# A change to a kernel

A Trainium2 kernel in Tile for eight cores. Each change is traced through the code before it is run; then its result is given, and at the end why.

## The inputs

From the reference program:

~~~python
D_MODEL = 1024
BATCH = 1
SEQ = 256
DEPTH = 2
CTX_LEN = 256
GRID_W = 64
N_MOD = 9
EPS = 1e-6
D_FF = 256 * (-(-(8 * D_MODEL // 3) // 256))
SSD_HEAD_DIM = 64
SSD_HEADS = D_MODEL // SSD_HEAD_DIM
SSD_INNER = SSD_HEADS * SSD_HEAD_DIM
SSD_GROUPS = 2
SSD_STATE = 128
SSD_CONV = 5
SSD_CHUNK = 128
CONV_DIM = SSD_INNER + 2 * SSD_GROUPS * SSD_STATE
POOL_WINDOWS = (2, 4, 8, 16)
N_POOL = len(POOL_WINDOWS)
POOL_WIDTH = D_MODEL
POOL_GROUP = POOL_WIDTH // N_POOL
MIX_A_WIDTH = SSD_INNER + POOL_WIDTH
IN_A = SSD_INNER + CONV_DIM + 2 * SSD_HEADS + POOL_WIDTH
NA_HEAD_DIM = 64
NA_HEADS = D_MODEL // NA_HEAD_DIM
NA_WIDTH = NA_HEADS * NA_HEAD_DIM
WIN_ROWS = 8
WIN_COLS = 16
COL_BLOCK = 16
COL_BAND = COL_BLOCK + WIN_COLS
N_EVEN = (DEPTH + 1) // 2
N_ODD = DEPTH // 2
kernel_name = 'hybrid_ssd_pool_natten_macaron_dit'
_drawn_inputs = setup_float32
def setup_float32(seed: int = 0) -> dict:
    key = jax.random.key(0)
    ks = jax.random.split(key, 26)
    f32 = jnp.float32
    D = D_MODEL
    def nrm(k, shape, scale):
        return jax.random.normal(k, shape, f32) * scale
    dt0 = jnp.exp(jax.random.uniform(ks[14], (N_EVEN, 2, SSD_HEADS), f32, math.log(1e-3), math.log(1e-1)))
    return {
        'x': nrm(ks[0], (BATCH, SEQ, D), 1.0),
        'c': nrm(ks[1], (BATCH, D), 1.0),
        'ctx': nrm(ks[2], (BATCH, CTX_LEN, D), 1.0),
        'c_ctx': nrm(ks[3], (D,), 1.0),
        'ada_w': nrm(ks[4], (DEPTH, D, N_MOD * D), D ** -0.5),
        'ada_b': nrm(ks[5], (DEPTH, N_MOD * D), 0.02),
        'norm_g': 1.0 + nrm(ks[6], (DEPTH, 3, D), 0.1),
        'ffn_w1': nrm(ks[7], (DEPTH, 2, D, D_FF), D ** -0.5),
        'ffn_w3': nrm(ks[8], (DEPTH, 2, D, D_FF), D ** -0.5),
        'ffn_w2': nrm(ks[9], (DEPTH, 2, D_FF, D), D_FF ** -0.5),
        'ssd_in_w': nrm(ks[10], (N_EVEN, D, IN_A), D ** -0.5),
        'ssd_conv_w': nrm(ks[11], (N_EVEN, SSD_CONV, CONV_DIM), SSD_CONV ** -0.5),
        'ssd_conv_b': nrm(ks[12], (N_EVEN, CONV_DIM), 0.02),
        'ssd_dt_bias': dt0 + jnp.log(-jnp.expm1(-dt0)),
        'ssd_a_log': jnp.log(jax.random.uniform(ks[13], (N_EVEN, 2, SSD_HEADS), f32, 1.0, 16.0)),
        'ssd_d': 1.0 + nrm(ks[15], (N_EVEN, SSD_HEADS), 0.1),
        'ssd_norm_g': 1.0 + nrm(ks[16], (N_EVEN, SSD_INNER), 0.1),
        'pool_w': nrm(ks[17], (N_EVEN, N_POOL, POOL_GROUP, POOL_GROUP), POOL_GROUP ** -0.5),
        'pool_scale': 1.0 + nrm(ks[18], (N_EVEN, POOL_WIDTH), 0.1),
        'mix_a_out_w': nrm(ks[19], (N_EVEN, MIX_A_WIDTH, D), MIX_A_WIDTH ** -0.5),
        'na_qkv_w': nrm(ks[20], (N_ODD, D, 3 * NA_WIDTH), D ** -0.5),
        'na_rpb': nrm(ks[21], (N_ODD, NA_HEADS, 2 * WIN_ROWS - 1, 2 * WIN_COLS - 1), 0.2),
        'na_out_w': nrm(ks[22], (N_ODD, NA_WIDTH, D), NA_WIDTH ** -0.5),
        'final_norm_g': 1.0 + nrm(ks[23], (D,), 0.1),
    }
def setup_float32(seed=0):
    import zlib
    import numpy as np
    out = dict(_drawn_inputs(seed))
    spreads = {}
    factors = {'ssd_conv_b': 7.458, 'ssd_d': 8.0, 'na_rpb': 5.56}
    for name, (base, spread) in spreads.items():
        noise = np.random.default_rng([zlib.crc32(name.encode()), seed]).standard_normal(out[name].shape)
        drawn = base * np.exp(spread * noise) if base else spread * noise
        out[name] = __import__('jax').numpy.asarray(drawn.astype(out[name].dtype))
    for name, factor in factors.items():
        out[name] = (out[name] * factor).astype(out[name].dtype)
    return out
def setup_inputs():
    return {k: jnp.asarray(v).astype(jnp.bfloat16) for k, v in setup_float32(0).items()}
~~~

## The kernel

This version passes the check below. Parts that the changes do not touch are left out, as marked.

~~~python
import numpy as np
import ml_dtypes
import concourse.bass as bass
from concourse import mybir
BF = mybir.dt.bfloat16
F32 = mybir.dt.float32
I32 = mybir.dt.int32
OP = mybir.AluOpType
AF = mybir.ActivationFunctionType
AX = mybir.AxisListType
W8 = ("core_a", "core_b", "hbm")
EPS = 1e-6
def input_shard_spec():
    return {
        "x": (None, None, W8),
        "ctx": (None, None, W8),
        "c": (None, W8),
        "c_ctx": (W8,),
        "ada_w": (None, W8, None),
        "norm_g": (None, None, W8),
        "ffn_w1": (None, None, None, W8),
        "ffn_w3": (None, None, None, W8),
# ... lines 23 to 28 left out
def _consts():
    i = np.arange(128)
    s, l = i[:, None], i[None, :]
    NEG = -30000.0
# ... lines 33 to 48 left out
def _pool_mats():
    t = np.arange(256)
    out = np.zeros((4, 256, 256), np.float32)
    for g, w in enumerate((2, 4, 8, 16)):
        lo = np.clip(t - w // 2, 0, 255)
        hi = np.clip(t + w - 1 - w // 2, 0, 255)
        tt = t[:, None]
        out[g] = ((tt >= lo[None]) & (tt <= hi[None])) / (hi - lo + 1)[None].astype(np.float32)
        out[g] -= np.eye(256)
    return out.reshape(1024, 256).astype(ml_dtypes.bfloat16)
def kernel(tc, ins, outs):
    from contextlib import ExitStack
    with ExitStack() as es:
        _body(tc, ins, outs, es)
class _Model:
    XL = 150.0
    def __init__(self):
        self.eng = dict.fromkeys(("PE", "ACT", "DVE", "POOL"), 0.0)
        self.fin = {}
        self.by = {}
        self.use = {}
        self.dma = 0.0
        self.tick = {}
        self.table = None
        self.read = {}
    def pe_cost(self, t, cols, rows, floor):
        k = int((t + 8650.0) // 3413.333)
        def warm(j):
            return self.tick.get(j - 1, 0) >= 3060
        c = cols * (0.833 if not warm(k) else 0.513 if warm(k - 1) else 0.427)
        self.tick[k] = self.tick.get(k, 0) + cols * rows / 128.0
        return max(c, floor)
    def when(self, name, e):
        t = self.fin.get(name, 0.0)
        return t + (0.0 if e == "PE" and self.by.get(name) == "PE" else self.XL)
    def record(self, e, op, out, srcs, extra):
        n = 1
# ... lines 86 to 96 left out
        if e == "PE":
            cols = n
            if any("float32" in str(x.dtype) for x in srcs):
                cols *= 4
            t = max(t, self.read.get(out.name, -self.XL) + self.XL)
            c = self.pe_cost(t, cols, srcs[0].shape[0], 27.0 if out.shape[0] == 128 else 80.0)
        elif e == "ACT":
            c = (50 if psum else 93) + 0.836 * n
            f = {"Exp": "e", "Tanh": "e", "Silu": "s", "Softplus": "l"}.get(str(extra).split(".")[-1])
            if f and f != self.table and not (f == "e" and str(extra).endswith("Tanh") and self.table == "s"):
                self.table = f
                c += 1283
        elif e == "DVE":
            half = not psum and all("float32" not in str(x.dtype) for x in list(srcs) + [out])
            c = 64 + n * (0.6 if half and op != "scalar_tensor_tensor" else 1.04)
            if psum and op == "scalar_tensor_tensor":
                c += 60
        else:
# ... lines 115 to 118 left out
        self.by[out.name] = e
        for x in srcs:
            self.use[x.name] = max(self.use.get(x.name, 0.0), t)
            if e != "PE":
                self.read[x.name] = max(self.read.get(x.name, 0.0), t)
    def exchange(self, dst, src, ns):
        t = max(self.eng["POOL"], self.fin.get(src.name, 0.0)) + 500.0
        t = max(t, self.dma) + ns
        self.dma = t
        self.fin[dst.name] = t + 250.0
        self.by[dst.name] = "DMA"
class _Eng:
    def __init__(self, real, e, model):
        self.__dict__.update(real=real, e=e, model=model)
    def __getattr__(self, op):
        f = getattr(self.real, op)
        if op == "dma_start" or not callable(f):
            return f
        def call(*a, **kw):
            r = f(*a, **kw)
            out = kw.get("out", a[0] if a else None)
            vals = list(a[1:] if "out" not in kw else a) + [v for k, v in kw.items() if k != "out"]
            srcs = [x for x in vals if hasattr(x, "name") and hasattr(x, "space")]
            extra = a[2] if op == "activation" and len(a) > 2 else None
            self.model.record(self.e, op, out, srcs, extra)
            import sys
            print("MD", r.ins.name, self.e, self.model.eng[self.e], out.name, file=sys.stderr)
            return r
        return call
class _Sched:
    def __init__(self, model):
        self.m = model
        self.tasks = []
        self.ev = set()
        self.idle = None
    def add(self, gen, prio, *deps):
        self.tasks.append([gen, prio, deps])
    def post(self, name):
        self.ev.add(name)
    def ready(self, deps):
        t = 0.0
        for d in deps:
            if isinstance(d, str):
                if d not in self.ev:
                    return None
            elif isinstance(d, int):
# ... lines 165 to 173 left out
    def run(self):
        while self.tasks:
            now = self.m.eng["PE"]
            best = None
            for k in self.tasks:
                r = self.ready(k[2])
                if r is not None:
                    key = (max(r, now + 40.0), k[1])
                    if best is None or key < best[0]:
                        best = (key, k)
            assert best is not None, "all tasks blocked"
            k = best[1]
            if self.idle is not None and best[0][0] - now > 400.0:
                self.idle(best[0][0] - 250.0)
            try:
                y = next(k[0])
            except StopIteration:
                self.tasks.remove(k)
                continue
            k[1], k[2] = y[0], y[1:]
def _body(tc, ins, outs, es):
    nc = tc.nc
    mdl = _Model()
    V, A, T, G = [
        _Eng(x, e, mdl) for x, e in ((nc.vector, "DVE"), (nc.scalar, "ACT"), (nc.tensor, "PE"), (nc.gpsimd, "POOL"))
    ]
    S = nc.sync
    wp = es.enter_context(tc.tile_pool(name="wp", bufs=1))
    ap = es.enter_context(tc.tile_pool(name="ap", bufs=1))
    adp = es.enter_context(tc.tile_pool(name="adp", bufs=3))
    pmm = es.enter_context(tc.tile_pool(name="pmm", bufs=1, space=bass.MemoryType.PSUM))
    psm = es.enter_context(tc.tile_pool(name="psm", bufs=2, space=bass.MemoryType.PSUM))
    pyy = es.enter_context(tc.tile_pool(name="pyy", bufs=1, space=bass.MemoryType.PSUM))
    sch = _Sched(mdl)
    NMM = 5
    ring = {}
    spare = set()
    def slot(t, tag, n):
        r = ring.setdefault(tag, [])
        r.append(t.name)
        if len(r) > n:
            mdl.fin["slot" + t.name] = mdl.use.get(r[-1 - n], 0.0) + 150.0
        return t
    def W(shape, dt, name):
        return wp.tile(shape, dt, name=name, tag=name)
    def B(shape, dt, tag, bufs=1):
        return slot(ap.tile(shape, dt, name=tag, tag=tag, bufs=bufs), tag, bufs)
    banks = [None] * NMM
    def free_banks():
        return [
            (0.0 if n is None else mdl.use.get(n, 0.0), k)
            for k, n in enumerate(banks)
            if n is None or n in spare or n in mdl.read
        ]
    sch.banks = free_banks
    def PM(dt=F32):
        f = free_banks()
        assert f, "no bank to write to"
        u, k = min(f)
        t = pmm.tile([128, 512 if dt == F32 else 1024], dt, name="mm", tag=f"mm{k}")
        if banks[k] is not None:
            mdl.fin["slot" + t.name] = u + 150.0
        banks[k] = t.name
        return t
    def PS(dt=F32):
        return slot(psm.tile([128, 512 if dt == F32 else 1024], dt, name="sm", tag="sm"), "sm", 2)
    cdram = nc.inline_tensor(_consts(), name="k_consts")
    pdram = nc.inline_tensor(_pool_mats(), name="k_pool")
    xin = {"l": W([128, 2, 128], BF, "xin_l"), "c": W([128, 2, 128], BF, "xin_c")}
    cst = W([128, 8 * 128 + 64], BF, "cst")
    cid = W([128, 256], BF, "cid")
    crow = W([2, 128], BF, "crow")
    vec = W([128, 128], BF, "vec")
    vecb = W([128, 128], BF, "vecb")
    hv = W([128, 10], BF, "hv")
    w13 = {}
    w13f = {}
    w2 = {}
    for i in range(2):
        for j in range(2):
            if (i, j) != (1, 1):
# ... lines 255 to 257 left out
                w13[i, j] = t[:, 0:5632].rearrange("p (u k f) -> p u k f", u=2, k=8)
                w2[i, j] = W([128, 3, 1024], BF, f"w2_{i}{j}")
    w13[1, 1] = w13[0, 0]
    w13f[1, 1] = w13f[0, 0]
    w2[1, 1] = w2[0, 0]
    inw = W([128, 8, 644], BF, "inw")
    plm = W([128, 2, 256], BF, "plm")
    plw = W([128, 256], BF, "plw")
    outw = W([128, 3, 1024], BF, "outw")
    qkv = inw[:, :, 0:384]
    now = outw[:, 0, :]
    pT = outw[:, 1:3, :].rearrange("p h (k q) -> p h k q", k=4)
    tt = W([14, 127], BF, "tt")
    nab = W([128, 2, 2, 4, 64], BF, "nab")
# ... lines 272 to 281 left out
    for t_, ns in ((crow, 2500.0), (xin["c"], 2800.0), (cid, 3300.0), (xin["l"], 3200.0), (vec, 6500.0)):
        mdl.fin[t_.name] = ns
    hist = []
    depth = [3]
# ... lines 286 to 289 left out
    def wload(out, in_, ns):
        i = S.dma_start(out=out, in_=in_)
        if len(hist) >= depth[0]:
            tc.add_manual_dep(
                i.ins,
                hist[-depth[0]].ins.name,
                mybir.DependencyInfo(mybir.DependencyClass.Sync, mybir.DependencyReason.DATA),
                reason="pace",
            )
        for g in gate_on:
            tc.add_manual_dep(
                i.ins,
                g.ins.name,
                mybir.DependencyInfo(mybir.DependencyClass.Sync, mybir.DependencyReason.DATA),
                reason="order",
            )
        gate_on.clear()
        hist.append(i)
        t = max(dma_t[0], mdl.eng["PE"])
        if len(lf) >= depth[0]:
            t = max(t, lf[-depth[0]] + 800.0)
        dma_t[0] = t + ns * 1.15
        lf.append(dma_t[0] + 1100.0)
        mdl.fin[out.name] = lf[-1]
        if smalls:
            o, x = smalls.pop(0)
            S.dma_start(out=o, in_=x)
        return lf[-1]
    def load_ada(i, j):
        t = adp.tile([128, 3072], BF, name="ada", tag="ada")
        for h in range(2):
            e = wload(
                t[:, h * 1536 : h * 1536 + 1536],
                ins["ada_w"][i, :, j * 1024 + h * 1536 : j * 1024 + h * 1536 + 1536],
                1180,
            )
        return t, e
# ... lines 327 to 335 left out
    )
    def load_ffn(i, j, after=()):
        for h in range(2):
            for n, nm in enumerate(("ffn_w1", "ffn_w3")):
                src = ins[nm][i, j].rearrange("(k p) f -> p k f", p=128)
                if after and after[2 * h + n] is not None:
                    gate_on.append(after[2 * h + n])
                wload(w13[i, j][:, n, 4 * h : 4 * h + 4, :], src[:, 4 * h : 4 * h + 4, :], 1090)
        src = ins["ffn_w2"][i, j]
        if after:
            return
        load_w2(i, j)
    def load_w2(i, j, after=None):
        src = ins["ffn_w2"][i, j]
        if after is not None:
            gate_on.append(after)
        for k in range(2):
            wload(w2[i, j][:, k, :], src[k * 128 : k * 128 + 128, :], 760)
        wload(w2[i, j][0:96, 2, :], src[256:352, :], 570)
    est = {}
    def early_loads(after):
        dma_t[0] = 7300.0
        load_ffn(0, 0, after)
    def early_loads2():
        dma_t[0] = 14500.0
# ... lines 361 to 383 left out
        iw = ins["ssd_in_w"][0].rearrange("(k p) f -> p k f", p=128)
        wload(inw[:, :, 128:256], iw[:, :, bass.ds(pid * 128 + 1024, 128)], 1456)
        wload(inw[:, :, 256:384], iw[:, :, bass.ds(g4 * 128 + 2048, 128)], 1456)
        wload(inw[:, :, 384:512], iw[:, :, bass.ds(g4 * 128 + 2304, 128)], 1456)
        wload(inw[:, :, 640:642], iw[:, :, bass.ds(pid * 2 + 2560, 2)], 448)
        wload(inw[:, :, 642:644], iw[:, :, bass.ds(pid * 2 + 2576, 2)], 448)
        est["prep"] = dma_t[0] + 2000
        wload(inw[:, :, 0:128], iw[:, :, bass.ds(pid * 128, 128)], 1456)
        wload(inw[:, :, 512:640], iw[:, :, bass.ds(pid * 128 + 2592, 128)], 1456)
        wload(plm[:], pdram[bass.ds(g2 * 256, 256), :].rearrange("(c p) l -> p c l", p=128), 364)
        wload(plw[:], ins["pool_w"][0].rearrange("g c d -> (g c) d")[bass.ds(pid * 128, 128), :], 200)
        wload(outw[:, 0:1, :], ins["mix_a_out_w"][0][bass.ds(pid * 128, 128), :].unsqueeze(1), 760)
        for k in range(2):
            wload(
                outw[:, 1 + k : 2 + k, :],
                ins["mix_a_out_w"][0][bass.ds(g2 * 256 + (1024 + k * 128), 128), :].unsqueeze(1),
                760,
            )
        load_ffn(0, 1)
        for o, x in smalls:
            S.dma_start(out=o, in_=x)
        smalls.clear()
    ada1 = []
    def late_loads():
        depth[0] = 1
        for j in (0, 3, 6):
            ada1.append(load_ada(1, j))
        load_ffn(1, 0)
        scr = nc.dram_tensor("na_scr", [14, 64 * 127], BF)
        S.dma_start(
            out=scr[:, :].rearrange("a (q u) -> a q u", u=127),
            in_=tt[:].unsqueeze(1).to_broadcast([14, 64, 127]),
        )
        for qr in range(4):
            for h in range(2):
                e0 = 7 * h + 3 - qr
                src = scr[e0 : e0 + 4, 63 : 63 + 64 * 126].rearrange("e (q u) -> q e u", u=126)[:, :, 0:64]
                S.dma_start(out=nab[64 * (qr % 2) : 64 * (qr % 2) + 64, h, qr // 2, :, :], in_=src)
        load_ffn(1, 1)
    def na_loads():
        qw = ins["na_qkv_w"][0].rearrange("(k p) f -> p k f", p=128)
        for j in (1, 2, 0):
            wload(qkv[:, :, j * 128 : (j + 1) * 128], qw[:, :, bass.ds(pid * 128 + j * 1024, 128)], 1456)
        wload(now, ins["na_out_w"][0], 760)
    def cc(n):
        return cst[:, n * 128 : (n + 1) * 128]
    U, L, GT, LT, MF, MB = [cc(n) for n in range(1, 7)]
    ID, ONE = cid[:, 0:128], cid[:, 128:256]
    TRI = (U, L)
    MASK = (MF, MB)
    DEC = (GT, LT)
    xdtp = {s: W([128, 2, 2, 256], BF, f"xdtp_{s}") for s in "cl"}
    hpd = {(s, c): W([128, 2, 256], BF, f"hpd_{s}{c}") for s in "cl" for c in range(2)}
    xpad = {(s, m): W([128, 260], BF, f"xpad_{s}{m}") for s in "cl" for m in range(3)}
    vpad = W([128, 4, 2, 128], BF, "vpad")
    qpad = W([128, 2, 256], BF, "qpad")
    hb = {s: W([128, 8, 256], BF, f"hb_{s}") for s in "cl"}
    rb = {s: W([128, 8, 256], BF, f"rb_{s}") for s in "cl"}
    ssb = [W([128, 8, 2], F32, f"ssb{n}") for n in range(13)]
    mdb = [W([128, 8, n], F32, f"mdb{k}") for k, n in enumerate((6, 12, 18))]
    fin = [W([128, 8, 128], BF, f"fin{t}") for t in range(2)]
    ssh = [W([128, 8, 1], F32, f"ssh{t}") for t in range(2)]
    ssb0 = W([128, 8, 4], F32, "ssb_0")
    shf = [W([128, 8, 4], BF, "shf0"), W([128, 8, 6], BF, "shf1")]
    shared = [hb[s][:] for s in "cl"] + [rb[s][:] for s in "cl"] + [t[:] for t in ssb] + [t[:] for t in mdb] + [t[:] for t in fin] + [t[:] for t in ssh] + [ssb0[:], shf[0][:], shf[1][:]]
    cc_ = es.enter_context(
        tc.collective(replica_groups=[list(range(8))], shared_outs=shared, sems=52)
    )
    sems = list(cc_.sems)
    import sys
    def LOG(*a):
        print("LOG", *a, file=sys.stderr)
    def gather(dst, src):
        mdl.exchange(dst, src, 1470.0 * dst.free_size() / 2048 if dst.free_size() >= 1024 else 40.0)
        LOG("ag" if dst.shape[-1] == 256 else "ag_small", mdl.fin[dst.name])
        sem = sems.pop(0)
        n = cc_.remote_dma_broadcast_einops(dst, src, remote_sem=sem, repeat="R p f -> S p R f")
        cc_.wait_inc(sem, n, acquire=[dst])
    def a2a(dst, src):
        mdl.exchange(dst, src, 1470.0 * dst.free_size() / 2048 if dst.free_size() >= 1024 else 140.0)
        LOG("a2a" if dst.shape[-1] == 256 else "a2a_small", mdl.fin[dst.name])
        sem = sems.pop(0)
        n = cc_.remote_dma_broadcast_einops(dst, src, remote_sem=sem, rearrange="R p S f -> S p R f")
        cc_.wait_inc(sem, n, acquire=[dst])
# ... lines 468 to 470 left out
    identf = W([128, 128], F32, "identf")
    p = PS(BF)
    T.transpose(p[:, 0:2], crow[:], ID[0:2, 0:2])
    A.activation(s2[:], p[:, 0:2], AF.Silu)
    V.tensor_copy(out=identf[:], in_=ID)
# ... lines 476 to 496 left out
    def mod_part(i, at, j0, nj, k, ns, prio):
        ps = PS()
        src = W([128, 8, nj, 2], F32, f"mds{k}")
        for t in range(nj * 8):
            col = (t % 24) * 128
            T.matmul(ps[:, 2 * t : 2 * t + 2], lhsT=at[t // 24][:, col : col + 128], rhs=s2[:], start=True, stop=True)
            if t % 24 == 23 and t + 1 < nj * 8:
                yield prio, at[(t + 1) // 24]
        modsrc[0] = V.tensor_copy(out=src[:], in_=ps[:, 0 : 16 * nj].rearrange("p (j q s) -> p q j s", j=nj, q=8))
        a2a(mdb[k][:], src[:].rearrange("p q j s -> p q (j s)"))
        yield 0.0, mdb[k]
        red = W([128, nj * 2], F32, f"mdr{k}")
        V.tensor_reduce(out=red[:], in_=mdb[k][:].rearrange("p r f -> p f r"), axis=AX.X, op=OP.add)
        V.tensor_tensor(
            out=mods[i][:, j0 : j0 + nj, :],
            in0=red[:].rearrange("p (j s) -> p j s", s=2),
            in1=vT[:, 9 * i + j0 : 9 * i + j0 + nj].unsqueeze(2).to_broadcast([128, nj, 2]),
            op=OP.add,
        )
        if k:
            js = (3, 6) if i == 0 else (0, 3, 6)
            sh = W([128, 2 * len(js)], BF, f"shs{i}")
            for q, j in enumerate(js):
                V.tensor_copy(out=sh[:, 2 * q : 2 * q + 2], in_=mods[i][:, j, :])
            gather(shf[i][:], sh[:])
        for n in ns:
            mod_finish(i, n)
        sch.post(f"mod{i}{ns[0]}")
    X = {}
    def load_x(s):
        p = PS(BF)
        for c in range(2):
            T.transpose(p[:, c * 128 : c * 128 + 128], xin[s][:, c, :], ID)
        X[s] = B([128, 256], F32, f"X{s}", bufs=2)
        V.tensor_copy(out=X[s][:], in_=p[:, 0:256])
    SI = {"l": 0, "c": 1}
# ... lines 533 to 549 left out
    def rstd_bcast(s, src, prio, *need):
        sq = B([128, 256], BF, "sq" + s)
        square(sq[:], src)
        yield 0.0, sq
        p = PS()
        for c in range(2):
            T.matmul(p[:, c : c + 1], lhsT=sq[:, c * 128 : c * 128 + 128], rhs=ONE[:, 0:1], start=True, stop=True)
        ss = B([128, 2], F32, "ss" + s)
        V.tensor_scalar(out=ss[:], in0=p[:, 0:2], scalar1=128 * EPS, scalar2=None, op0=OP.add)
# ... lines 559 to 563 left out
        V.tensor_reduce(out=tot[:], in_=dst[:].rearrange("p r f -> p f r"), axis=AX.X, op=OP.add)
        y = newton(tot[:], s)
        yield (0.0, y) + need
        p2 = PS()
        for c in range(2):
            T.matmul(
# ... lines 570 to 576 left out
    def first_stats():
        ps = PS()
        for q, s in enumerate("cl"):
            sq = B([128, 256], BF, "sq" + s)
# ... lines 581 to 593 left out
    def first_rstd():
        tot = W([128, 4], F32, "tot0")
        V.tensor_reduce(out=tot[:], in_=ssb0[:].rearrange("p r f -> p f r"), axis=AX.X, op=OP.add)
        y = newton(tot[:], "z", n=4)
        for q, s in enumerate("cl"):
            p2 = PS()
            for c in range(2):
                T.matmul(
# ... lines 602 to 608 left out
    def norm_gather(s, i, n, prio, first=False):
# ... lines 610 to 625 left out
    def stats(s, sq, ev):
        p = PS()
        for c in range(2):
            T.matmul(p[:, c : c + 1], lhsT=sq[:, c * 128 : c * 128 + 128], rhs=ONE[:, 0:1], start=True, stop=True)
        yield from stats_tail(s, p, ev)
    def stats_tail(s, p, ev):
        ss = B([128, 2], F32, "ss" + s)
        V.tensor_scalar(out=ss[:], in0=p[:, 0:2], scalar1=128 * EPS, scalar2=None, op0=OP.add)
# ... lines 634 to 638 left out
        V.tensor_reduce(out=tot[:], in_=dst[:].rearrange("p r f -> p f r"), axis=AX.X, op=OP.add)
# ... lines 640 to 655 left out
    def scale_gather(s, i, n, prio, warmf=None, need=None):
        k = SI[s]
        def send():
            h = B([128, 256], BF, "hloc" + s)
            V.tensor_scalar(out=h[:], in0=X[s][:], scalar1=gs[:, 3 * i + n, k : k + 1], scalar2=None, op0=OP.mult)
            gather(hb[s][:], h[:])
# ... lines 662 to 672 left out
    bT = {}
    def ffn_bias(i, j, prio):
        p = PS()
        c0 = 2 if i == 0 else 4 * j
        for m, M in enumerate((128, 128, 96)):
            for u in range(2):
                q = 2 * (2 * m + u)
                for k in range(8):
                    o = (u * 8 + k) * 352 + m * 128
                    T.matmul(
                        p[:, q : q + 2],
                        lhsT=w13f[i, j][:, o : o + 128],
                        rhs=shf[i][:, k, c0 : c0 + 2],
                        start=(k == 0),
                        stop=(k == 7),
                    )
                yield (prio,)
        b = W([128, 6, 2], F32, f"bT{i}{j}")
        V.tensor_copy(out=b[:, 0:4, :].rearrange("p a s -> p (a s)"), in_=p[:, 0:8])
        V.tensor_copy(out=b[0:96, 4:6, :].rearrange("p a s -> p (a s)"), in_=p[0:96, 8:12])
        bT[i, j] = b
        sch.post(f"b{i}{j}")
    def evac(out, in_):
        n = out.free_size()
        t = mdl.when(in_.name, "ACT")
        a = max(mdl.eng["ACT"], t) + 50 + 0.836 * n
        v = max(mdl.eng["DVE"], t) + 64 + 1.04 * n
        if a <= v:
            A.copy(out, in_)
        else:
            V.tensor_copy(out=out, in_=in_)
    def square(out, src):
        t = mdl.when(src.name, "ACT")
        if max(mdl.eng["ACT"], t) + 307.0 <= max(mdl.eng["DVE"], t) + 335.0:
            A.activation(out, src, AF.Square)
        else:
            V.tensor_tensor(out=out, in0=src, in1=src, op=OP.mult)
# ... lines 710 to 727 left out
    def ffn(s, i, j, prio, warmf=None, halves=False):
# ... lines 729 to 734 left out
        def first(m, M, p):
            sg = B([128, 256], BF, "sg", bufs=2)
            if not late:
                A.activation(sg[0:M, :], p[0:M, 0:256], AF.Silu)
                return sg
            t1 = B([128, 256], F32, "t1", bufs=2)
            V.tensor_tensor(out=t1[0:M, :], in0=p[0:M, 0:256], in1=rsb[s][0:M, :], op=OP.mult)
            A.activation(sg[0:M, :], t1[0:M, :], AF.Silu, bias=bT[i, j][0:M, 2 * m, k_ : k_ + 1])
            return sg
# ... lines 744 to 758 left out
        def known():
            ev = (f"b{i}{j}", f"r{s}{i}{n}")
            return sch.ready(ev) is not None and mdl.when(rsb[s].name, "DVE") < mdl.eng["PE"] + 300.0
# ... lines 762 to 797 left out
        def w2mm(o, dt, m):
            M = (128, 128, 96)[m]
            T.matmul(
                o,
                lhsT=w2[i, j][0:M, m, dt * 128 : dt * 128 + 128],
                rhs=hid[m][0:M, :],
                start=(m == 0),
                stop=(m == 2),
            )
# ... lines 807 to 830 left out
    def prep():
        p = PS(BF)
        T.transpose(p[:, 0:20], vecb[0:20, :], ID[0:20, 0:20])
        V.tensor_copy(out=vB[:], in_=p[:, 0:20])
        t0 = mdl.eng["PE"]
        for j in range(15):
            if j % 2:
                V.tensor_scalar(out=diag[:, j, :], in0=ID, scalar1=vB[:, j : j + 1], scalar2=None, op0=OP.mult)
            else:
                A.activation(diag[:, j, :], ID, AF.Copy, scale=vB[:, j : j + 1])
            yield 0.5, t0 + 400.0 * (j + 1)
        V.tensor_scalar(out=dcol[0:64, :], in0=hv[0:64, 8:9], scalar1=0.5, scalar2=None, op0=OP.mult)
        V.tensor_scalar(out=dcol[64:128, :], in0=hv[64:128, 9:10], scalar1=0.5, scalar2=None, op0=OP.mult)
        V.tensor_scalar(out=diagD[:], in0=ID, scalar1=dcol[:], scalar2=None, op0=OP.mult)
# ... lines 845 to 858 left out
        V.tensor_copy(out=mixb[:].rearrange("p u s -> p (u s)"), in_=p[:, 0:8])
        V.tensor_scalar(out=zb05[:], in0=mixb[:, 0, :], scalar1=0.5, scalar2=None, op0=OP.mult)
# ... lines 861 to 875 left out
    H = {}
    def head_view(ap3):
        return ap3.rearrange("p d (a b) -> p d a b", b=64)[:, :, 0:4:3, :]
# ... lines 879 to 886 left out
        V.scalar_tensor_tensor(out=num[:], in0=num[:], scalar=2.0, in1=ey[:], op0=OP.mult, op1=OP.mult)
        V.tensor_tensor(out=y1[:], in0=num[:], in1=y1[:], op=OP.add)
        V.scalar_tensor_tensor(out=dt[:], in0=raw[:], scalar=0.0, in1=y1[:], op0=OP.max, op1=OP.add)
        ndA = B([128, 2, 4], BF, "ndA" + s)
        V.tensor_tensor(out=ndA[:], in0=dt[:], in1=acoef[:].unsqueeze(1).to_broadcast([128, 2, 4]), op=OP.mult)
        dA = B([128, 2, 4], BF, "dA" + s)
        V.tensor_scalar(out=dA[:], in0=ndA[:], scalar1=-1.0, scalar2=None, op0=OP.mult)
        V.tensor_scalar(out=dt[:], in0=dt[:], scalar1=0.5, scalar2=None, op0=OP.mult)
# ... lines 895 to 903 left out
        V.scalar_tensor_tensor(out=wdt[:], in0=dec[:, :, 0:4], scalar=0.5, in1=dt[:], op0=OP.mult, op1=OP.mult)
# ... lines 905 to 952 left out
        V.tensor_tensor(out=tz[:], in0=pz[:, 0:256], in1=r[:], op=OP.mult)
# ... lines 954 to 959 left out
        V.scalar_tensor_tensor(out=zs[:], in0=zt[:], scalar=1.0, in1=zv[:], op0=OP.add, op1=OP.mult)
# ... lines 961 to 998 left out
    def mixer(s, prio):
# ... lines 1000 to 1046 left out
                def small(tag):
                    return B([128, 2, 4], F32, tag + s)
# ... lines 1049 to 1114 left out
        pst = pyy.tile([128, 512], F32, name="st", tag="st")
# ... lines 1116 to 1123 left out
        def S_(c, d):
            return pst[:, 256 * c + 128 * d : 256 * c + 128 * d + 128].rearrange("p (h e) -> p h e", h=2)
        def advance(prev, c, d, name):
            t = B([128, 2, 64], F32, "hadv", bufs=2)
            V.tensor_tensor(
                out=t[:],
                in0=prev,
                in1=dec[:, c, 4 + 2 * d : 6 + 2 * d].unsqueeze(2).to_broadcast([128, 2, 64]),
                op=OP.mult,
            )
            o = W([128, 2, 64], F32, name)
            V.tensor_tensor(out=o[:], in0=t[:], in1=S_(c, d), op=OP.add)
            return o
        def put(c, d, src):
            V.tensor_scalar(out=head_view(hpd[s, c][:])[:, d], in0=src, scalar1=0.5, scalar2=None, op0=OP.mult)
# ... lines 1139 to 1176 left out
        py = pyy.tile([128, 512], F32, name="py", tag="st")
# ... lines 1178 to 1195 left out
        V.scalar_tensor_tensor(out=yz[:], in0=py[:, 0:256], scalar=0.5, in1=zs[:], op0=OP.mult, op1=OP.mult)
# ... lines 1197 to 1201 left out
        V.scalar_tensor_tensor(out=yn[:], in0=yz[:], scalar=vT[:, 25:26], in1=r[:, 0:256], op0=OP.mult, op1=OP.mult)
# ... lines 1203 to 1205 left out
        def omm(p, q, e, m):
            T.matmul(
                p[:, e * 256 : e * 256 + 256],
                lhsT=outw[:, wk[m], q * 128 : q * 128 + 128],
                rhs=rhs[m],
                start=(m == 0),
                stop=(m == 2),
            )
# ... lines 1214 to 1232 left out
    vb = {s: W([128, 128], F32, f"vb_{s}") for s in "cl"}
    def nabias():
        V.tensor_tensor(
            out=nab[:].rearrange("p h t r c -> p (h t r) c"),
            in0=nab[:].rearrange("p h t r c -> p (h t r) c"),
            in1=cst[:, 1024:1088].unsqueeze(1).to_broadcast([128, 16, 64]),
            op=OP.add,
        )
    def kv_bias(prio):
        p = PS()
        for u in range(2):
            for k in range(8):
                T.matmul(
                    p[:, 2 * u : 2 * u + 2],
                    lhsT=qkv[:, k, u * 128 : u * 128 + 128],
                    rhs=shf[1][:, k, 2:4],
                    start=(k == 0),
                    stop=(k == 7),
                )
        V.tensor_copy(out=bqk[:].rearrange("p u s -> p (u s)"), in_=p[:, 0:4])
        yield (prio,)
        p = PS()
        for q, s in enumerate("lc"):
            for k in range(8):
                T.matmul(
                    p[:, q * 128 : q * 128 + 128],
                    lhsT=shf[1][:, k, 2 + q : 3 + q].to_broadcast([128, 128]),
                    rhs=qkv[:, k, 256:384],
                    start=(k == 0),
                    stop=(k == 7),
                )
            V.tensor_copy(out=vb[s][:], in_=p[:, q * 128 : q * 128 + 128])
        nabias()
        sch.post("bkv")
    def kv(s, prio):
# ... lines 1268 to 1292 left out
        V.tensor_tensor(out=tk[:], in0=pk[:, 0:256], in1=r[:], op=OP.mult)
# ... lines 1294 to 1309 left out
        for c in range(2):
            for hh in range(2):
                V.scalar_tensor_tensor(
                    out=vpad[:, k0 + c, hh, hh * 64 : hh * 64 + 64],
                    in0=pv[:, c * 128 + hh * 64 : c * 128 + hh * 64 + 64],
                    scalar=rtok[s][:, c : c + 1],
                    in1=vb[s][:, hh * 64 : hh * 64 + 64],
                    op0=OP.mult,
                    op1=OP.add,
                )
        yield (prio,) + ((qpad, kT[s]) if s == "l" else ())
    HG = "lc"
# ... lines 1322 to 1328 left out
    def down_half(i, j, t, hid, prio):
        y = B([128, 8, 128], BF, "ysrc" + HG[t])
        for d in range(0, 8, 4):
            p = PM()
            for e in range(4):
                for m, M in enumerate((128, 128, 96)):
                    T.matmul(
                        p[:, e * 128 : e * 128 + 128],
                        lhsT=w2[i, j][0:M, m, (d + e) * 128 : (d + e) * 128 + 128],
                        rhs=hid[m][0:M, :],
                        start=(m == 0),
# ... lines 1340 to 1345 left out
        a2a(rbh[t], y[:])
        sch.post(f"y{t}{i}{j}")
    def residual_half(t, i, n):
        r = rbh[t]
        yield 0.0, r
        p = PS()
        for q in range(8):
            T.matmul(p[:, 0:128], lhsT=ID, rhs=r[:, q, :], start=(q == 0), stop=(q == 7))
# ... lines 1354 to 1363 left out
    def newton1(tot, s):
        y = B([128, 1], F32, "ny0" + s)
        V.tensor_scalar(
            out=y[:].bitcast(I32), in0=tot.bitcast(I32), scalar1=-0.5, scalar2=1597463007.0, op0=OP.mult, op1=OP.add
        )
        for it, c in enumerate((-3.0, -12.0)):
            u = B([128, 1], F32, f"na{it}" + s)
            V.scalar_tensor_tensor(out=u[:], in0=y[:], scalar=tot, in1=y[:], op0=OP.mult, op1=OP.mult)
            z = B([128, 1], F32, f"ny{it + 1}" + s)
            V.scalar_tensor_tensor(out=z[:], in0=u[:], scalar=c, in1=y[:], op0=OP.add, op1=OP.mult)
            y = z
        return y
    def sumsq_half(t):
        sq = B([128, 128], BF, "sq" + HG[t])
        square(sq[:], Xh[t])
        return sq
    def send_sum(t, sq):
        p = PS()
        T.matmul(p[:, 0:1], lhsT=sq[:], rhs=ONE[:, 0:1], start=True, stop=True)
        ss = B([128, 1], F32, "ss" + HG[t])
        A.activation(ss[:], p[:, 0:1], AF.Copy, scale=256.0, bias=256 * 128 * EPS)
        dst = ssh.pop(0)
        gather(dst[:], ss[:])
        return dst
    def rstd_half(t, dst):
        tot = B([128, 1], F32, "tot" + HG[t])
        V.tensor_reduce(out=tot[:], in_=dst[:].rearrange("p r f -> p f r"), axis=AX.X, op=OP.add)
        return newton1(tot[:], HG[t])
    sqh = {}
    sent = []
    def stats_both(n):
        p = PS()
        for t in range(2):
            T.matmul(p[:, t : t + 1], lhsT=sqh[t][:], rhs=ONE[:, 0:1], start=True, stop=True)
        yield from stats_tail("l", p, f"r{n}")
    def send_half(t, n, warmf=None):
        h = B([128, 128], BF, "hloc" + HG[t])
        V.tensor_scalar(out=h[:], in0=Xh[t], scalar1=gs[:, 3 + n, 0:1], scalar2=None, op0=OP.mult)
        gather(hbh[t], h[:])
        if warmf is not None:
            A.activation(warm[:], warm[:], warmf)
        sqh[t] = sumsq_half(t)
        sent.append(n)
        if sent.count(n) == 2:
            sch.add(stats_both(n), 0.0, sqh[0], sqh[1])
    def scale_up(t, pp, hid):
# ... lines 1410 to 1418 left out
        def part(m):
            M = Ms[m]
            c0 = 256 * (m % 2)
            ts[m] = B([128, 2, 128], F32, ("t3", "t1", "t3")[m], bufs=2)
            V.tensor_tensor(
                out=ts[m][0:M],
                in0=pp[m // 2][0:M, c0 : c0 + 256].rearrange("p (u q) -> p u q", u=2),
                in1=r[0:M, tok].unsqueeze(1).to_broadcast([M, 2, 128]),
                op=OP.mult,
            )
            sg[m] = B([128, 128], BF, "sg", bufs=2)
            A.activation(sg[m][0:M, :], ts[m][0:M, 0, :], AF.Silu, bias=b[0:M, 2 * m, 0:1])
        def join(m):
            M = Ms[m]
            hd = B([128, 128], BF, f"hid{m}" + g)
            V.scalar_tensor_tensor(
                out=hd[0:M, :],
                in0=ts[m][0:M, 1, :],
                scalar=b[0:M, 2 * m + 1, 0:1],
                in1=sg[m][0:M, :],
                op0=OP.add,
                op1=OP.mult,
            )
            hid.append(hd)
        part(0)
        part(1)
        join(0)
        yield 0.0, f"u{t}2"
        yield 0.0, pp[1]
        part(2)
        join(1)
        join(2)
        sch.post(f"h{t}")
    def tail(t, prio):
        g = HG[t]
        tok = slice(t * 128, t * 128 + 128)
        yield prio, f"y{t}10"
        Xh[t] = X["l"][:, tok]
        yield from residual_half(t, 1, 0)
        send_half(t, 1, None if t else AF.Exp)
        h = hbh[t]
        yield prio, h
        p = PM()
        for u in range(2):
            for k in range(8):
                T.matmul(
                    p[:, u * 128 : u * 128 + 128],
                    lhsT=qkv[:, k, u * 128 : u * 128 + 128],
                    rhs=h[:, k, :],
                    start=(k == 0),
                    stop=(k == 7),
                )
        for k in range(8):
            T.matmul(p[:, 256:384], lhsT=h[:, k, :], rhs=qkv[:, k, 256:384], start=(k == 0), stop=(k == 7))
        yield 0.0, "bkv", "r1"
        yield 0.0, rsb["l"]
        r, y = rsb["l"], rtok["l"]
        kq = B([128, 2, 128], F32, "t1", bufs=2)
        V.tensor_tensor(
            out=kq[:],
            in0=p[:, 0:256].rearrange("p (u q) -> p u q", u=2),
            in1=r[:, tok].unsqueeze(1).to_broadcast([128, 2, 128]),
            op=OP.mult,
        )
        if t == 0:
            kT["l"] = W([128, 256], BF, "kT_l")
        A.activation(kT["l"][:, tok], kq[:, 1, :], AF.Identity, bias=bqk[:, 1, 0:1])
        for hh in range(2):
            r0 = hh * 64
            V.tensor_scalar(
                out=qpad[r0 : r0 + 64, hh, tok],
                in0=kq[r0 : r0 + 64, 0, :],
                scalar1=bqk[r0 : r0 + 64, 0, 0:1],
                scalar2=0.125,
                op0=OP.add,
                op1=OP.mult,
            )
        for hh in range(2):
            V.scalar_tensor_tensor(
                out=vpad[:, t, hh, hh * 64 : hh * 64 + 64],
                in0=p[:, 256 + hh * 64 : 320 + hh * 64],
                scalar=y[:, t : t + 1],
                in1=vb["l"][:, hh * 64 : hh * 64 + 64],
                op0=OP.mult,
                op1=OP.add,
            )
        sch.post(f"kv{t}")
        yield prio, "kv0", "kv1"
        yield prio, kT["l"], qpad
        sc = []
        for hh in range(2):
            ps = PM()
            lq = qpad[:, hh, tok]
            T.matmul(ps[:, 256:512], lhsT=lq, rhs=kT["c"][:], start=True, stop=True)
            T.matmul(ps[:, 0:256], lhsT=lq, rhs=kT["l"][:], start=True, stop=False)
            T.matmul(ps[:, 0:256], lhsT=ID, rhs=nab[:, hh, t].rearrange("p r c -> p (r c)"), start=False, stop=True)
            nm = B([128, 1], F32, f"nmax{hh}{t}")
            V.tensor_reduce(out=nm[:], in_=ps[:], axis=AX.X, op=OP.max, negate=True)
            pr = B([128, 512], BF, f"edec{hh}" + g)
            sm = B([128, 1], F32, f"psum{hh}{t}")
            A.activation(pr[:], ps[:], AF.Exp, bias=nm[:], accum_out=sm[:])
            sc.append((pr, sm))
        yield 0.0, sc[0][0]
        pn = []
        for hh, (pr, sm) in enumerate(sc):
            rc = B([128, 1], F32, f"rcp{hh}{t}")
            V.reciprocal(rc[:], sm[:])
            q = B([128, 512], BF, f"gdec{hh}" + g)
            V.tensor_scalar(out=q[:], in0=pr[:], scalar1=rc[:], scalar2=None, op0=OP.mult)
            pn.append(q)
        for hh in range(2):
            yield prio, pn[hh]
            pt = PS(BF)
            for k in range(4):
                T.transpose(pt[:, k * 128 : k * 128 + 128], pn[hh][:, k * 128 : k * 128 + 128], ID)
            evac(pT[:, hh, :, tok], pt[:, 0:512].rearrange("p (k q) -> p k q", k=4))
        yield prio, pT
        po = PM()
        for hh in range(2):
            for k in range(4):
                T.matmul(
                    po[:, 0:128],
                    lhsT=vpad[:, k, hh, :],
                    rhs=pT[:, hh, k, tok],
                    start=(hh == 0 and k == 0),
                    stop=(hh == 1 and k == 3),
                )
        oT = W([128, 128], BF, f"oT{t}")
        evac(oT[:], po[:, 0:128])
        yield prio, oT
        y = B([128, 8, 128], BF, "ysrc" + g)
        for d in range(0, 8, 4):
            p = PM()
            for e in range(4):
                T.matmul(
                    p[:, e * 128 : e * 128 + 128],
                    lhsT=now[:, (d + e) * 128 : (d + e) * 128 + 128],
                    rhs=oT[:],
                    start=True,
                    stop=True,
                )
            evac(y[:, d : d + 4, :].rearrange("p a b -> p (a b)"), p[:])
        a2a(rbh[t], y[:])
        yield from residual_half(t, 1, 1)
# ... lines 1563 to 1568 left out
        for m, M in enumerate((128, 128, 96)):
            if m != 1:
                pp.append(PM())
            p = pp[-1]
            c0 = 256 * (m % 2)
# ... lines 1574 to 1584 left out
            if m:
                sch.post(f"u{t}{m}")
            yield (prio,)
        yield prio, f"h{t}"
# ... lines 1589 to 1593 left out
        V.tensor_scalar(out=xg[:], in0=Xh[t], scalar1=vT[:, 24:25], scalar2=None, op0=OP.mult)
        p = PS(BF)
        T.transpose(p[:, 0:128], xg[:], ID)
        fs = W([128, 128], BF, f"fs{t}")
# ... lines 1598 to 1612 left out
    def keep_clock(until):
        f = free_banks()
        if len(f) < 2 or min(f)[0] + 200.0 > mdl.eng["PE"]:
            return
        p = PM()
        spare.add(p.name)
        while mdl.eng["PE"] < until:
            T.matmul(p[:, 0:128], lhsT=ID, rhs=ONE, start=True, stop=True)
    def stream_c():
# ... lines 1622 to 1632 left out
        yield from kv("c", 9)
        sch.post("kvc")
    def stream_l():
        yield from g["l"]
        yield from ffn("l", 0, 0, 2, AF.Exp)
        late_loads()
        sch.post("late")
        yield from scale_gather("l", 0, 1, 4, None, "mod01")
        yield from mixer("l", 4)
        na_loads()
        sch.post("naw")
        yield from scale_gather("l", 0, 2, 6)
        yield from ffn("l", 0, 1, 6)
        yield 1.0, "mod10"
        yield from scale_gather("l", 1, 0, 8)
        yield from ffn("l", 1, 0, 8, None, True)
    def mods0():
        yield from mod_part(0, [ada0[1][0], ada0[2][0]], 3, 6, 1, (1, 2), 0.7)
        yield 2.9, inw, shf[0]
        yield from mix_bias(2.9)
        yield 4.4, w2[0, 1], shf[0]
        yield from ffn_bias(0, 1, 4.4)
    def mods1():
        yield 4.5, "late"
        yield 4.5, ada1[0][0]
        yield from mod_part(1, [a[0] for a in ada1], 0, 9, 2, (0, 1, 2), 4.5)
        yield 5.5, w2[1, 0], shf[1]
        yield from ffn_bias(1, 0, 5.5)
        yield 6.5, "naw"
        yield 6.5, inw
        yield from kv_bias(6.5)
        yield 6.6, w2[1, 1]
        yield from ffn_bias(1, 1, 6.6)
    def prep_():
        yield from prep()
        sch.post("prep")
    with tc.manual_schedule():
        load_x("c")
        load_x("l")
        i1 = first_stats()
        for t in list(xpad.values()) + list(xdtp.values()) + list(hpd.values()) + [vpad, qpad]:
            G.memset(t[:], 0.0)
        p = PM(BF)
        T.transpose(p[:, 0:26], vec[0:26, :], ID[0:26, 0:26])
        V.tensor_copy(out=vT[:], in_=p[:, 0:26])
        V.tensor_scalar(out=vT[:, 18:26], in0=vT[:, 18:26], scalar1=32.0, scalar2=None, op0=OP.mult)
        mp = mod_part(0, [ada0[0][0]], 0, 3, 0, (0,), 0.0)
        next(mp)
        early_loads((None, i1, modsrc[0], None))
        first_rstd()
        for _ in mp:
            pass
        g = {}
        for s in "cl":
            g[s] = norm_gather(s, 0, 0, 1 if s == "c" else 2, True)
            next(g[s])
        early_loads2()
        sch.add(mods0(), 1.5, ada0[1][0])
        sch.add(prep_(), 0.5, est["prep"])
        sch.add(mods1(), 4.5)
# ... lines 1693 to 1696 left out
        sch.idle = keep_clock
        sch.run()
~~~

## The check

Each version is built for the chip and then run in the instruction-level simulator with its race detector on. The run must end, and the outputs must be finite and agree with the reference within bounds. A version can fail by a data race, a semaphore race, a deadlock, NaN or inf, wrong values, a read of memory that it has not written, or a refusal by the build. The simulator fills memory that was never written with NaN and refuses most reads of bytes that still belong to an earlier tile. Tile gives a tile its slot at its first write; tiles of one tag take their slots in the order in which the code first writes them, while other ready work may be reordered; a deadlock over slots is found when the kernel is built.

## Change 1, to the kernel above

~~~diff
--- before.py
+++ after.py
@@ -208,6 +208,7 @@
     NMM = 5
     ring = {}
     spare = set()
+    hold = set()
     def slot(t, tag, n):
         r = ring.setdefault(tag, [])
         r.append(t.name)
@@ -223,7 +224,7 @@
         return [
             (0.0 if n is None else mdl.use.get(n, 0.0), k)
             for k, n in enumerate(banks)
-            if n is None or n in spare or n in mdl.read
+            if n is None or n in spare or n in mdl.read and n not in hold
         ]
     sch.banks = free_banks
     def PM(dt=F32):
@@ -419,12 +420,12 @@
                 e0 = 7 * h + 3 - qr
                 src = scr[e0 : e0 + 4, 63 : 63 + 64 * 126].rearrange("e (q u) -> q e u", u=126)[:, :, 0:64]
                 S.dma_start(out=nab[64 * (qr % 2) : 64 * (qr % 2) + 64, h, qr // 2, :, :], in_=src)
-        load_ffn(1, 1)
     def na_loads():
         qw = ins["na_qkv_w"][0].rearrange("(k p) f -> p k f", p=128)
         for j in (1, 2, 0):
             wload(qkv[:, :, j * 128 : (j + 1) * 128], qw[:, :, bass.ds(pid * 128 + j * 1024, 128)], 1456)
         wload(now, ins["na_out_w"][0], 760)
+        load_ffn(1, 1)
     def cc(n):
         return cst[:, n * 128 : (n + 1) * 128]
     U, L, GT, LT, MF, MB = [cc(n) for n in range(1, 7)]
@@ -1459,6 +1460,7 @@
         h = hbh[t]
         yield prio, h
         p = PM()
+        hold.add(p.name)
         for u in range(2):
             for k in range(8):
                 T.matmul(
@@ -1468,6 +1470,7 @@
                     start=(k == 0),
                     stop=(k == 7),
                 )
+            yield (prio,)
         for k in range(8):
             T.matmul(p[:, 256:384], lhsT=h[:, k, :], rhs=qkv[:, k, 256:384], start=(k == 0), stop=(k == 7))
         yield 0.0, "bkv", "r1"
@@ -1493,15 +1496,6 @@
                 op0=OP.add,
                 op1=OP.mult,
             )
-        for hh in range(2):
-            V.scalar_tensor_tensor(
-                out=vpad[:, t, hh, hh * 64 : hh * 64 + 64],
-                in0=p[:, 256 + hh * 64 : 320 + hh * 64],
-                scalar=y[:, t : t + 1],
-                in1=vb["l"][:, hh * 64 : hh * 64 + 64],
-                op0=OP.mult,
-                op1=OP.add,
-            )
         sch.post(f"kv{t}")
         yield prio, "kv0", "kv1"
         yield prio, kT["l"], qpad
@@ -1518,6 +1512,17 @@
             sm = B([128, 1], F32, f"psum{hh}{t}")
             A.activation(pr[:], ps[:], AF.Exp, bias=nm[:], accum_out=sm[:])
             sc.append((pr, sm))
+        for hh in range(2):
+            V.scalar_tensor_tensor(
+                out=vpad[:, t, hh, hh * 64 : hh * 64 + 64],
+                in0=p[:, 256 + hh * 64 : 320 + hh * 64],
+                scalar=y[:, t : t + 1],
+                in1=vb["l"][:, hh * 64 : hh * 64 + 64],
+                op0=OP.mult,
+                op1=OP.add,
+            )
+        hold.discard(p.name)
+        sch.post(f"v{t}")
         yield 0.0, sc[0][0]
         pn = []
         for hh, (pr, sm) in enumerate(sc):
@@ -1528,11 +1533,11 @@
             pn.append(q)
         for hh in range(2):
             yield prio, pn[hh]
-            pt = PS(BF)
+            pt = PM(BF)
             for k in range(4):
                 T.transpose(pt[:, k * 128 : k * 128 + 128], pn[hh][:, k * 128 : k * 128 + 128], ID)
             evac(pT[:, hh, :, tok], pt[:, 0:512].rearrange("p (k q) -> p k q", k=4))
-        yield prio, pT
+        yield prio, pT, "v0", "v1"
         po = PM()
         for hh in range(2):
             for k in range(4):
@@ -1658,11 +1663,11 @@
         yield from mod_part(1, [a[0] for a in ada1], 0, 9, 2, (0, 1, 2), 4.5)
         yield 5.5, w2[1, 0], shf[1]
         yield from ffn_bias(1, 0, 5.5)
-        yield 6.5, "naw"
-        yield 6.5, inw
-        yield from kv_bias(6.5)
-        yield 6.6, w2[1, 1]
-        yield from ffn_bias(1, 1, 6.6)
+        yield 8.5, "naw"
+        yield 8.5, inw
+        yield from kv_bias(8.5)
+        yield 11.5, w2[1, 1]
+        yield from ffn_bias(1, 1, 11.5)
     def prep_():
         yield from prep()
         sch.post("prep")
~~~

### Trace

1. Hunks in order.
 - `hold = set()`: a Python set of names; no memory.
 - `free_banks`: a bank whose tile is in `hold` is not offered, although `mdl.read` has its name. Tags mm0..mm4.
 - `load_ffn(1, 1)` leaves the end of `late_loads` and goes after the `now` load in `na_loads`: tiles `w13[0,0]` and `w2[0,0]` under their alias names, the pacing chain `hist`.
 - `tail`: `hold.add(p.name)` after `p = PM()`, and a `yield (prio,)` after each u group.
 - `tail`: the two vpad writes move from before `kv{t}` to after the scores, followed by `hold.discard` and `post(f"v{t}")`.
 - `pt` changes from `PS(BF)` to `PM(BF)`, that is from tag sm (2 slots) to an mm bank.
 - The wait before `po` gains "v0", "v1".
 - `mods1`: priorities 6.5 become 8.5, and 6.6 becomes 11.5.

2. The `hold` expression. `n is None or n in spare or n in mdl.read and n not in hold`: `and` binds first, so only the third arm is narrowed. `p` comes from `PM()` in `tail` and is never added to `spare`, which only `keep_clock` fills. So a held bank is not offered until the discard. Names must be one per tile for this to work. `banks[k] = t.name` and `mdl.use` keyed by name already depend on that.

3. Does every use of `p` fall inside the hold? Writes: columns 0:128, 128:256, 256:384, in 24 matmuls. Reads: `kq` reads 0:256, then the moved pair reads `256 + hh * 64 : 320 + hh * 64`, which is 256:320 and 320:384. Between them the generator yields at "kv0","kv1" and again at `kT["l"], qpad`. After `kq`, the name is in `mdl.read`, so without the hold another `PM()` could take the bank while two reads were still to be written in the code. With it, `hold.discard(p.name)` stands after both reads. The name `p` is not rebound in that stretch: the scores use `ps`, and `p = PM()` comes again only in the `now` loop. That closes the question of a stale bank.

4. PSUM flags over the new yield. Each u group runs k=0..7 with `start=(k == 0)` and `stop=(k == 7)`, so at the yield no group is open. Per the Trainium skill's PSUM page, the start flag clears bits over the bank and leaves data alone, so the start of u=1 does not harm u=0's finished columns. The bank is exclusive to `p` while unread, since its name is not in `mdl.read`.

5. Can the assert "no bank to write to" fire? Five banks. Both tails held: 2. Scores: `ps` for hh=0 is allocated, then read by `tensor_reduce` and the Exp in the same trip, so it is offered again before hh=1 asks. Each tail step needs one bank at a time. `pt`: four transposes, then `evac` reads it, with no yield between; one bank. `po` and the `now` banks are likewise read in their own step. In the up projection a tail keeps `pp[0]` and `pp[1]`, two banks, but by then its own `p` was discarded. Worst among the two tails: two for one's `pp`, one for the other's `p`, two left. And when one tail is in `pp`, "v0" and "v1" were both posted, so neither `p` is held at all: four with both in `pp`, one left. `kv("c")` may own banks beside held ones, but its body and the tests in `ready` are left out. The visible totals do not exceed five.

6. Order of vpad against `po`. `po` reads `vpad[:, k, hh, :]` for k=0..3. k=0 is written by tail 0 and k=1 by tail 1. Before, "kv0" and "kv1" covered both writes. Now "kv{t}" is posted before them, so those no longer cover vpad. The new wait `yield prio, pT, "v0", "v1"` does: each event is posted after the writes of its tail have been emitted, so `po` is later in program order and the dependency is tracked. Is there a circle? v0 needs kv0, kv1, `kT["l"]`, `qpad`; v1 needs the same; neither needs the other's v. Closed.

7. Operands of the moved writes. `y` is `rtok["l"]`, bound before the yields; `y` is rebound only at `ysrc`, after. Could `rtok["l"]` be rewritten meanwhile? The next `stats_both` is added at `sent.count(n) == 2`, for the next n, which needs both tails past `po`, hence past both v events. PSUM in0, SBUF scalar and in1 on VectorE: one PSUM tensor, as before the move. `vb["l"]` comes from `kv_bias`, before "bkv", which the tail still waits for.

8. `pt` as `PM(BF)`: shape [128, 1024] bf16 is 2048 bytes, one bank, the same size as the F32 form. Transposes write columns 0:512 in four runs of 128, even and aligned. The early `p = PM(BF)` for `vec` has this form too. ACT or DVE reads it; neither is barred from PSUM.

9. The moved load. `load_ffn(1, 1)` overwrites `w13[0,0]` and `w2[0,0]`. It is now emitted later, so every (0,0) reader that was ahead of it still is. Readers of (1,1): `ffn_bias(1, 1)`, after "naw", posted after `na_loads()`; and the tails, which start on `y{t}10`, posted by `stream_l` in `ffn("l", 1, 0, …)` after `na_loads()`. Both come later. On the pacing chain each load waits for the one before at depth 1; the qkv loads no longer wait behind the ffn loads, and `load_ffn(1,1)` waits for `now`. Nothing the mixer needs is behind it. The wait `w2[1, 1]` reads `mdl.fin` under the shared name, refreshed by then since "naw" was passed.

10. The priority of the biases. `kv_bias`: each PS tile is copied before or without an intervening yield, so no sm slot is left open. `ffn_bias(1, 1)`: `p = PS()`, then six `yield (prio,)` with `p` unread until the end. Tag sm has two slots, and `PS` has no guard as `PM` has. At 11.5 this may run among the tails. Suspicion: bias takes slot A and holds it over its yields, which leaves slot B alone to both tails' `residual_half`, and A's release needs bias matmuls later in the code.

11. How likely is that? Pacing puts the w2 load about 34 us after `na_loads` (four loads of ~3 us, seven of ~3), roughly where the tails run. One bias step is 8 matmuls, about 0.22 us; six are about 1.3 us. Two sm allocations must fall inside, with the first still holding B at the second. In attention, `pt` was the dense sm user (two per tail) and it is gone from that tag. What is left is `residual_half`, `send_sum`/`stats_both` and the final transpose; two exchanges of 1024 elements are ~735 ns apart. An overlap of two is possible. Even then the remaining bias matmuls depend only on loaded weights and `shf[1]`. Bodies of `residual_half` and `stats_tail` are left out in part. It stays a possibility, not a finding.

12. `bT[1, 1]` is read in `scale_up`, whose head is left out; whether it waits for "b11" is not visible. `kv("c")` and its wait for "bkv" are left out likewise. No guess is made.

13. Weighing. Every hole the edit opens has a matching closure: the late read of `p` by `hold`, the late vpad by "v0"/"v1", the aliased weights by "naw". The riskiest new access is the delayed read of `p[:, 256:384]`, closed by `hold.discard(p.name)` after it. The remaining risk is a slot cycle on tag sm from `ffn_bias(1, 1)` at 11.5, which would be found as a deadlock at build. The forecast is a pass.

Verdict before the run: it passes the check (chance of passing: 71 in 100).

### Result

The version passed the check.

## Why change 1 passed

A near version deadlocked:

~~~text
concourse.bass_interp.DeadlockException: Deadlock detected!
Tile mm_2891 (needed by I-2892, InstMatmult from kernel.py::138) is waiting for a slot of tag 'mm4' of pool 'pmm' (bufs=1); all of that tag's slots are held by mm_2769.
If the tiles on a line above must be live at the same time, raise bufs= for their tag or give some of them another tag.
Core 0, ins I-2893, InstMatmult from kernel.py::138 deadlocked waiting for instruction I-2892, InstMatmult from kernel.py::138 to start in instruction I-2893
Core 0, ins I-2894, InstMatmult from kernel.py::138 deadlocked waiting for instruction I-2893, InstMatmult from kernel.py::138 to start in instruction I-2894
[cut]
~~~

From that version to this one:

~~~diff
--- before.py
+++ after.py
@@ -209,4 +209,5 @@
     ring = {}
     spare = set()
+    hold = set()
     def slot(t, tag, n):
         r = ring.setdefault(tag, [])
@@ -224,5 +225,5 @@
             (0.0 if n is None else mdl.use.get(n, 0.0), k)
             for k, n in enumerate(banks)
-            if n is None or n in spare or n in mdl.read
+            if n is None or n in spare or n in mdl.read and n not in hold
         ]
     sch.banks = free_banks
@@ -1460,4 +1461,5 @@
         yield prio, h
         p = PM()
+        hold.add(p.name)
         for u in range(2):
             for k in range(8):
@@ -1520,4 +1522,5 @@
                 op1=OP.add,
             )
+        hold.discard(p.name)
         sch.post(f"v{t}")
         yield 0.0, sc[0][0]
~~~

The riskiest edit moves the two vpad writes that read `in0=p[:, 256 + hh * 64 : 320 + hh * 64]` behind the score matmuls. Earlier, `kq` has already read `p`, so `p.name` is in `mdl.read`, and `free_banks` would offer its bank again. The scores' own `ps = PM()`, or the other tail's, could then pick that bank.

Each mm tag has one slot (`bufs=1`). A new tile's first matmul waits for the old tile's release, which waits for all its accessors, the late vpad reads included. Those reads stand later in the code: each tail's follow the `tensor_reduce` and the Exp on both of its own score tiles. A score tile placed in that bank therefore waits for reads that stand behind its own `tensor_reduce`, which in turn waits for the blocked matmul.

The near version lacks exactly `hold`, and it stopped there: `mm_2891`, needed by a matmul, waits for the slot of `mm4`, "held by mm_2769". The diff changes only whether the bank of a name in `hold` is offered, and `hold` names nothing but the tails' projection tiles, which makes `mm_2769` one of them. That `mm_2891` is a score tile is not stated by the message, which gives no source role.

Here `and n not in hold` keeps the bank off the list until `hold.discard(p.name)`, after both reads. The order of vpad before `po` is kept by `yield prio, pT, "v0", "v1"`. The deciding rule, a slot freed only after its tile's last accessor, is how Tile releases slots, and inside `tc.manual_schedule()` each engine issues its instructions in the order written; the message shows that the slot was still held.

On a chip. No chip run of this version is shown, and a pass in the simulator leaves that open.

The trace in hindsight. Steps 2 and 3 decided it: `hold` spans every yield between `kq` and the moved reads. Step 3 calls the danger a "stale bank"; without `hold` the near version met a slot deadlock.

Step 5's "each tail step needs one bank at a time" holds for the `now` loop and the score loop: they take two in turn, each read before the next. Its "worst" case, two for one's `pp` and one for the other's `p`, is false, as its own next sentence shows: no `p` is held once a tail is in `pp`. Its "one left" with both tails in `pp` is right: five less four.

The 34 us of step 11 is an estimate from the kernel's own timing model, not a measured time.

The sm-slot doubt of steps 10 and 11 is settled for this build: no deadlock. Steps 5, 11 and 12 rested partly on left-out lines.

To carry over. When a read of a PSUM tile is moved past later allocations from a hand-kept bank list, check that the list withholds that bank until the moved read has been written in the code.
